# A change to a kernel

A Trainium2 kernel in raw Bass. Each change is traced through the code before it is run; then its result is given, and at the end why.

## The inputs

From the reference program:

~~~python
D_MODEL = 1024
BATCH = 1
SEQ = 256
DEPTH = 2
RET_WIDTH = D_MODEL // 2
RET_HEAD_DIM = 64
RET_HEADS = RET_WIDTH // RET_HEAD_DIM
DIFF_WIDTH = D_MODEL - RET_WIDTH
DIFF_HEAD_DIM = 64
DIFF_V_DIM = 2 * DIFF_HEAD_DIM
DIFF_HEADS = DIFF_WIDTH // DIFF_V_DIM
MIX_WIDTH = RET_WIDTH + DIFF_WIDTH
D_IN_PROJ = 4 * RET_WIDTH + 3 * DIFF_WIDTH
D_FF = -(-8 * D_MODEL // (3 * 256)) * 256
CHUNK = 128
Q_BLOCK = 128
EPS = 1e-6
CHUNK_2 = 64
HEAD_DIM = 64
NORM_EPS = 1e-6
A_HEADS = 4
A_W = A_HEADS * HEAD_DIM
A_LEFT_CHUNKS = 8
A_MAX_REL = 128
B_HEADS = 4
B_Q_LORA = 256
B_KV_LORA = 128
B_NOPE = 64
B_ROPE = 32
B_V = 64
ROPE_THETA = 10000.0
C_HEADS = 4
C_W = C_HEADS * HEAD_DIM
FORGET_BIAS_MEAN = 3.0
CONV_CH = 256
CONV_K = 31
N_BRANCH = 4
BRANCH_W = 256
D_FF_2 = 4 * D_MODEL
IN_SPLITS = (A_W, A_W, A_W,
             B_Q_LORA, B_KV_LORA, B_ROPE,
             C_W, C_W, C_W, C_HEADS,
             CONV_CH, CONV_CH)
IN_COLS = sum(IN_SPLITS)
_drawn_inputs = setup_inputs
def setup_inputs(seed=0):
    out = dict(first_inputs(seed))
    for name, value in second_inputs(seed + 1).items():
        if name != "x":
            out[name + "_2"] = value
    return out
def setup_inputs(seed=0):
    import zlib
    import numpy as np
    out = dict(_drawn_inputs(seed))
    spreads = {}
    factors = {'ret_norm_g': 4.038,
     'dq_norm_g': 3.789,
     'dk_norm_g': 3.652,
     'diff_norm_g': 3.439,
     'b_gate_2': 8.0,
     'rel_bias_2': 4.692,
     'g_q_lat_2': 8.0,
     'g_kv_lat_2': 7.835,
     'b_dw_2': 4.753,
     'g_conv_ln_2': 3.383,
     'b_conv_ln_2': 8.0}
    for name, (base, spread) in spreads.items():
        noise = np.random.default_rng([zlib.crc32(name.encode()), seed]).standard_normal(out[name].shape)
        drawn = base * np.exp(spread * noise) if base else spread * noise
        out[name] = __import__('jax').numpy.asarray(drawn.astype(out[name].dtype))
    for name, factor in factors.items():
        out[name] = (out[name] * factor).astype(out[name].dtype)
    return out
~~~

## The kernel

This version passes the check below. Parts that the changes do not touch are left out, as marked.

~~~python
from contextlib import ExitStack
import numpy as np
import concourse.bass as bass
from concourse import mybir
F32 = mybir.dt.float32
F32R = mybir.dt.float32r
I32 = mybir.dt.int32
ALU = mybir.AluOpType
ACT = mybir.ActivationFunctionType
AX = mybir.AxisListType
P = 128
SEQ = 256
R = SEQ // P
D = 1024
KT = D // P
DEPTH = 2
EPS = 1e-6
NB = 512
RING = 4
# ... lines 20 to 22 left out
RETW, HD = 512, 64
RH = RETW // HD
DH, DVD = 4, 128
# ... lines 26 to 28 left out
HALF = NB // 2
# ... lines 30 to 40 left out
UPS = FF2 // HALF
# ... lines 42 to 58 left out
C_ID, C_INV, C_NEG, C_LI, C_OML, C_POS, C_VEC, C_ROWS, C_HEAD = 0, 128, 144, 176, 178, 180, 182, 222, 350
# ... lines 60 to 76 left out
    for at, unit in ((C_MCH, 64), (C_MCA, 1)):
# ... lines 78 to 89 left out
S_X, S_XM, S_XR = 0, 4, 6
# ... lines 91 to 98 left out
STEPS_DVE1, STEPS_DVE2 = 27, 96
# ... lines 100 to 102 left out
class Place:
    def __init__(self, e):
        self.e, self.base, self.k = e, {}, {}
    def now(self, name):
        return self.base.get(name, 0) + self.k.get(name, 0)
    def next(self, name, n=1):
        self.k[name] = self.k.get(name, 0) + n
        return self.now(name)
    def index(self, name):
        return self.k.get(name, 0)
# ... lines 113 to 122 left out
    def layers(self, per, short=()):
# ... lines 124 to 132 left out
def build(nc, t, out):
    with ExitStack() as ctx:
        def sb(name, shape, dt=F32):
            return ctx.enter_context(nc.sbuf_tensor(name, shape, dt))
        def sem(name):
            return ctx.enter_context(nc.semaphore(name))
# ... lines 139 to 144 left out
        w_hi = sb("w_hi", [P, RING, 4, NB], F32R)
        w_lo = sb("w_lo", [P, RING, 4, NB], F32R)
# ... lines 147 to 179 left out
        decay = [decay01[:, h % 6] if h % 6 < 2 else
                 proj1[:, h // 2 - 1, DQ + (h % 2) * 2 * SEQ:DQ + (h % 2 + 1) * 2 * SEQ] for h in range(RH)]
        hid1T_hi = over("hid1T_hi", [P, FF1 // P, SEQ], 0, F32R)
        hid1T_lo = over("hid1T_lo", [P, FF1 // P, SEQ], 22, F32R)
# ... lines 184 to 212 left out
        hid2T_hi = over("hid2T_hi", [P, FF2 // P, SEQ], 0, F32R)
        hid2T_lo = over("hid2T_lo", [P, FF2 // P, SEQ], 32, F32R)
# ... lines 215 to 227 left out
        bank = [ctx.enter_context(nc.psum_tensor(f"bank{i}", [P, NB], F32)) for i in range(8)]
        acc, turn, score = [bank[0:2], bank[2:4]], bank[4:6], bank[6:8]
# ... lines 230 to 233 left out
        slab_in = [sem(f"slab_in{i}") for i in range(RING)]
        slab_rest_in = [sem(f"slab_rest_in{i}") for i in range(RING)]
# ... lines 236 to 245 left out
        lo_ready = sem("lo_ready")
        slab_used = sem("slab_used")
        acc_free = sem("acc_free")
        turned = sem("turned")
        turn_hi = sem("turn_hi")
        turn_free = sem("turn_free")
        scores = sem("scores")
        scores_out = sem("scores_out")
        soft_ready = sem("soft_ready")
        probs = sem("probs")
# ... lines 256 to 260 left out
        squares = sem("squares")
# ... lines 262 to 264 left out
        act_done = sem("act_done")
# ... lines 266 to 270 left out
        gated = sem("gated")
# ... lines 272 to 274 left out
        dve_step = sem("dve_step")
        pool_step = sem("pool_step")
        held = sem("held")
        layer_in = sem("layer_in")
        bgate_in = [sem(f"bgate_in{i}") for i in range(2)]
        cross_ready = sem("cross_ready")
# ... lines 281 to 286 stand in the diff
        gfin_in = sem("gfin_in")
        gained = sem("gained")
        out_ready = sem("out_ready")
        out_rest_ready = sem("out_rest_ready")
        out_done = sem("out_done")
        block = ctx.enter_context(nc.Block())
        def hold(e):
            e.sem_inc(held, 1)
        def rows_of(r):
            return slice(r * P, (r + 1) * P)
# ... lines 297 to 299 left out
        def _(sp):
# ... lines 301 to 304 left out
            def slab(*parts):
                assert len(parts) == 2
                sp.wait_ge(lo_ready, q.next("slab"))
                hold(sp)
                s = (q.index("slab") - 1) % RING
                for (dst, src), landed in zip(parts, (slab_in[s], slab_rest_in[s])):
                    sp.dma_start(dst(w_raw[:, s]), src).then_inc(landed, 16)
            def rows(w, k0, n, c0, cols):
                def part(a, b):
                    src = w[(k0 + a) * P:(k0 + b) * P, bass.ds(c0, cols)]
                    return lambda s: s[:, a:b, 0:cols], src.rearrange("(c p) n -> p c n", p=P)
                if n == 1:
                    h = cols // 2
                    src = w[k0 * P:(k0 + 1) * P, :]
# ... lines 319 to 321 left out
            def halves(w, k0, c0):
                src = w[k0 * P:(k0 + 4) * P, bass.ds(c0, HALF)]
                return src.rearrange("(c p) n -> p c n", p=P)
            for l in q.layers(dict(slab=len(KTS1))):
                w = {n: t[n][bass.ds(l, 1)].rearrange("o k n -> (o k) n")
                     for n in ("w_in", "w_out", "w_gate", "w_up", "w_down")}
                for k0 in (0, 4):
                    for n, c0 in enumerate(COLS1[:2]):
                        if (l, k0, n) == (0, 0, 0):
                            sp.wait_ge(lo_ready, q.next("slab"))
# ... lines 332 to 351 left out
            for l in q.layers(dict(slab=len(KTS2))):
# ... lines 353 to 381 left out
                for i in q.rounds(UPS // 4, dict(slab=4)):
                    for b in range(4):
                        src = w["w_up"][:, bass.ds(i * (2 * NB) + b * HALF, HALF)].rearrange("(c p) n -> p c n", p=P)
                        slab((lambda s: narrow(s)[:, 0:4, :], src[:, 0:4, :]),
                             (lambda s: narrow(s)[:, 4:8, :], src[:, 4:8, :]))
# ... lines 387 to 389 left out
            sp.wait_ge(acc_free, 2 + DEPTH * BLOCKS1 + DEPTH * BLOCKS2 - 1)
# ... lines 391 to 398 left out
        def _(pe):
            q = Place(pe)
            pe.sem_inc(slab_used, RING)
            def open_block():
                pe.wait_ge(acc_free, q.next("blk"))
                return acc[(q.index("blk") - 1) % 2]
            def read_out(blk):
                pe.wait_ge(acc_free, blk + 2)
            def slab_product(a, hi, lo, kts, cols, first, last, between=None):
                pe.wait_ge(lo_ready, q.next("slab") + RING)
                s = (q.index("slab") - 1) % RING
                for j, kt in enumerate(kts):
                    for r in range(R):
                        begin, end = first and j == 0, last and j == len(kts) - 1
                        o = a[r][:, 0:cols]
                        pe.matmul(o, hi[:, kt, rows_of(r)], w_hi[:, s, j, 0:cols], start=begin, stop=False)
                        pe.matmul(o, hi[:, kt, rows_of(r)], w_lo[:, s, j, 0:cols], start=False, stop=False)
                        mm = pe.matmul(o, lo[:, kt, rows_of(r)], w_hi[:, s, j, 0:cols], start=False, stop=end)
# ... lines 417 to 431 stand in the diff
                return (q.index("slab") - 1) % RING
            def half_product(a, s, js, kts, first=False, last=False):
                for j, kt in zip(js, kts):
                    for r in range(R):
                        begin, end = first and j == js[0], last and j == js[1]
                        pe.matmul(a[r][:, :], hT_hi[:, kt, rows_of(r)], w_hi[:, s, j, :], start=begin, stop=False)
                        pe.matmul(a[r][:, :], hT_hi[:, kt, rows_of(r)], w_lo[:, s, j, :], start=False, stop=False)
                        mm = pe.matmul(a[r][:, :], hT_lo[:, kt, rows_of(r)], w_hi[:, s, j, :], start=False, stop=end)
                return mm
            def wide_block(cols=NB):
                a = open_block()
                slab_product(a, hT_hi, hT_lo, range(0, 4), cols, True, False)
                slab_product(a, hT_hi, hT_lo, range(4, 8), cols, False, True)
            def turn_group(pieces, skip=0):
                pe.wait_ge(turn_free, q.next("turn"))
                b = turn[(q.index("turn") - 1) % 2]
                for src, col in pieces:
                    n, m = src.shape[0], src.shape[1]
                    tr = pe.transpose(b[0:m, col:col + n], src, ident[0:n, 0:n])
# ... lines 451 to 466 left out
            def first_block(product, cols=NB):
                all_turned()
                a, last = open_block(), q.now("blk") - 1
# ... lines 470 to 475 left out
            def first_pair(product, by_tiles=False):
                pe.wait_ge(turn_free, q.now("turn"))
                last, turned_to, a = q.now("blk"), q.now("turn"), [open_block()]
# ... lines 479 to 496 left out
            def score_bank():
                pe.wait_ge(scores_out, q.next("scores"))
# ... lines 499 to 510 left out
            pe.matmul(score[0][:, 0:2 * DEPTH], ones[0:HD, :], lprod[0:HD, :], start=True, stop=True).then_inc(lam_sums, 1)
# ... lines 512 to 514 left out
            for l in q.layers(dict(slab=len(KTS1), blk=BLOCKS1, turn=TURNS1, scores=16, dve=9)):
                projection = [q.now("blk") + n for n in range(len(COLS1) + 1)]
                group, item = {}, {}
                def diff_scores(h):
                    for m in range(2):
                        b = score_bank()
                        pe.wait_ge(turn_free, group["diff", h] + 2)
                        for r in range(R):
                            mm = pe.matmul(b[:, r * SEQ:(r + 1) * SEQ], qkT1[64 * m:64 * m + 64, h, rows_of(r)],
                                           qkT1[64 * m:64 * m + 64, h, SEQ:2 * SEQ], start=True, stop=True)
                        mm.then_inc(scores, 1)
# ... lines 526 to 529 left out
                def diff_values(h):
# ... lines 531 to 535 left out
                    for r in range(R):
                        for kt in range(R):
                            mm = pe.matmul(o[:, r * P:(r + 1) * P], combT1[:, h % 2, kt, rows_of(r)],
# ... lines 539 to 541 left out
                def ret_scores(h):
                    b, e, j = score_bank(), h % 2, h // 2
                    pe.wait_ge(turn_free, group["ret", j] + 2)
                    for st in range(R):
                        mm = pe.matmul(b[:, st * SEQ:(st + 1) * SEQ],
# ... lines 547 to 550 left out
                def ret_values(j):
# ... lines 552 to 555 left out
                    for e in range(2):
                        h = 2 * j + e
                        pe.wait_ge(scores_out, item[h] + 2)
                        for r in range(R):
                            for st in range(R):
                                mm = pe.matmul(o[:, r * P + e * HD:r * P + (e + 1) * HD],
# ... lines 562 to 564 left out
                    mm.then_inc(turned, 1)
# ... lines 566 to 634 left out
                half_product(a[0], s[0], (2, 3), (2, 3)).then_inc(slab_used, 1)
# ... lines 636 to 647 left out
                half_product(a[0], s[1], (2, 3), (6, 7), last=True).then_inc(slab_used, 1)
                half_product(a[1], s[3], (2, 3), (2, 3))
                turn_added()
                half_product(a[1], s[2], (2, 3), (6, 7), last=True).then_inc(slab_used, 2)
                def turn_hid1(blk):
                    read_out(blk)
                    turn_group([(hid1[:, r, c * P:(c + 1) * P], c * SEQ + r * P)
                                for c in range(2) for r in range(R)])
                first_block(slab_product)
# ... lines 657 to 660 left out
                earlier, last = q.now("turn"), q.now("blk")
                for b in range(2):
                    a = open_block()
                    for n in range(6):
                        kts = range(4 * n, min(4 * n + 4, FF1 // P))
                        if (b, n) == (0, 4):
# ... lines 667 to 673 stand in the diff
                            turn_added(skip=1)
            pe.wait_ge(consts_in, 16)
            for l in q.layers(dict(slab=len(KTS2), blk=BLOCKS2, turn=TURNS2, scores=12, pool=2, dve=6, hid=UPS,
                                          scaled=12, conv=1, out=3),
                              dict(turn=2)):
                projection = [q.now("blk") + n for n in range(len(COLS2) + 3)]
                group = {}
                def turn_head(g):
# ... lines 682 to 684 left out
                    elif g < 6:
# ... lines 686 to 690 left out
                def pair_scores(h):
                    pe.wait_ge(scores_out, q.now("scores") + 2)
                    pe.wait_ge(out_free, q.now("out") + 1)
                    pe.wait_ge(turn_free, group[h // 2] + 2)
                    q.next("scores", 2)
                    for at, n, cols in ((0, 0, P), (P, 2 * P, 2 * P)):
                        at_q = slice(0, P) if n == 0 else slice(P, 2 * P)
                        for e in range(2):
                            k = qkT2[e * HD:(e + 1) * HD, h // 2 % 3, :]
                            mm = pe.matmul(score[e][:, at:at + cols], k[:, at_q], k[:, 2 * P:2 * P + cols],
                                           start=True, stop=True)
                            if n:
                                mm.then_inc(scores, 1)
                def head_scores(h):
                    g = h - 2
                    pe.wait_ge(scores_out, q.next("scores") + 1)
# ... lines 707 to 709 left out
                    pe.matmul(b[:, P:3 * P], s[:, P:2 * P], s[:, 2 * P:4 * P], start=True, stop=True).then_inc(scores, 1)
# ... lines 711 to 714 left out
                def pair_values(h):
                    pe.wait_ge(turn_free, group["probs", h] + 2)
                    if h == 1:
                        pe.wait_ge(scores_out, q.now("scores") + 2)
# ... lines 719 to 730 left out
                    for kt, at, n in ((0, 0, SEQ), (1, 2 * P, P)):
                        for e in range(2):
                            mm = pe.matmul(score[1][e * HD:(e + 1) * HD, (c + 1) * SEQ - n:(c + 1) * SEQ],
                                           v(h - 1 + e, kt), softT2[:, e, at:at + n], start=kt == 0, stop=kt == 1)
                    if h % 4 == 3:
                        mm.then_inc(heads_out, 1)
# ... lines 737 to 843 left out
                def up_slab():
                    pe.wait_ge(lo_ready, q.next("slab") + RING)
                    return (q.index("slab") - 1) % RING
                def hidden(a, slab, kts):
                    hi, lo = narrow(w_hi[:, slab]), narrow(w_lo[:, slab])
                    for kt in kts:
                        for n in range(2):
# ... lines 851 to 853 left out
                            mm = pe.matmul(o[:, :], hi[:, kt, cols], hT[:, :, kt, :], start=kt == 0, stop=kt == KT - 1)
                            if not kt:
                                pe.matmul(o[:, 0:SEQ], lo[:, kt, cols], hT_hi[:, kt, :], start=False, stop=False)
                    if kt == KT - 1:
                        mm.then_inc(slab_used, 1)
# ... lines 859 to 862 left out
                last = q.now("blk")
                first = [(open_block(), up_slab())]
                hidden(*first[0], range(0, 4))
                read_out(last)
                turn_x(1)
                first.append((open_block(), up_slab()))
                hidden(*first[1], range(0, 4))
                for g in range(2):
                    pe.wait_ge(turn_free, q.now("turn") + 1 + g)
                    for opened in first:
                        hidden(*opened, range(4 + 2 * g, 6 + 2 * g))
                for _ in range(2):
                    hidden_block()
                for _i in q.rounds(UPS // 4 - 1, dict(slab=4, blk=4)):
                    for _ in range(4):
                        hidden_block()
                for b in range(2):
                    a = open_block()
# ... lines 881 to 890 stand in the diff
        def _(act):
            q = Place(act)
            act.dma_start(cst[:, 0:C_HEAD], t["consts"][:, 0:C_HEAD]).then_inc(ident_in, 16)
            for kt, landed in ((0, tile_in[0]), (2, tile_in[1]), (3, slab_rest_in[0])):
                act.dma_start(w_raw[:, 0, kt, :], t["w_in"][0, kt * P:(kt + 1) * P, COLS1[0]:COLS1[0] + NB]).then_inc(landed, 16)
            act.wait_ge(ident_in, 16)
            act.activation(small[:, B_DF:B_DF + 32], small[:, B_DF:B_DF + 32], ACT.Exp).then_inc(act_done, 1)
# ... lines 898 to 900 left out
            def split_hi(kts=4):
                s = q.index("slab") % RING
# ... lines 903 to 906 left out
                act.wait_ge(slab_used, q.now("slab"))
                act.copy(w_hi[:, s, 0:kts, :], w_raw[:, s, 0:kts, :]).then_inc(hi_ready, 1)
            def used(n):
                act.wait_ge(slab_used, q.next("used", n) + RING)
            def block_of():
                q.next("blk")
                return acc[(q.index("blk") - 1) % 2]
            def read_out(blk):
                act.wait_ge(acc_free, blk + 2)
# ... lines 916 to 920 left out
            def take_hi(dst):
                b = next_turn()
                n = dst.shape[1] * dst.shape[2]
                act.copy(dst, b[:, 0:n].rearrange("p (c n) -> p c n", n=SEQ)).then_inc(turn_hi, 1)
            def take_model(src_tiles, gain=None, skip=0):
# ... lines 926 to 929 left out
                ins.then_inc(turn_hi, 1)
            def table_of(function):
                act.activation(spare[:, :], cst[:, C_ID:C_ID + 1], function)
            def square_x(b):
                for r in range(R):
                    ins = act.activation(junk[:, :], x[:, r, b * NB:(b + 1) * NB], ACT.Square,
                                         accum_out=stat[:, S_X + 2 * b + r:S_X + 2 * b + r + 1])
                    step(ins) if r == 0 else ins.then_inc(squares, 1)
                act.wait_ge(squares, q.next("squares"))
# ... lines 939 to 952 left out
            rstd = [stat[:, S_XR + r:S_XR + r + 1] for r in range(R)]
# ... lines 954 to 968 left out
            act.activation(lam[:, 0:4], score[0][:, 0:4], ACT.Exp).then_inc(act_done, 1)
# ... lines 970 to 972 left out
            act.copy(w_hi[:, 1, 0:2, :], w_raw[:, 1, 0:2, :]).then_inc(second_hi, 1)
            act.wait_ge(slab_rest_in[1], q.now("in1"))
            act.copy(w_hi[:, 1, 2:4, :], w_raw[:, 1, 2:4, :]).then_inc(hi_ready, 1)
# ... lines 976 to 985 left out
            for l in q.layers(per1):
# ... lines 987 to 991 left out
                def take_proj(at, n, function=ACT.Copy):
                    used(n)
                    a = block_of()
                    act.wait_ge(acc_free, q.now("blk") + 1)
                    for r in range(R):
                        ins = act.activation(proj1[:, r, at:at + NB], a[r][:, :], function, scale=rstd[r])
                    ins.then_inc(acc_free, 1)
# ... lines 999 to 1150 left out
            per2 = dict(heads=3, slab=len(KTS2), used=len(KTS2), blk=BLOCKS2, turn=TURNS2, soft=12, act_job=1,
                        rstd=4, squares=5, conv=1, hid=UPS, step=STEPS_ACT2,
                        **{f"in{s}": 16 * len(KTS2) // RING for s in range(RING)})
            for l in q.layers(per2, dict(used=8, slab=AHEAD, turn=2, **{f"in{s}": 16 for s in range(AHEAD)})):
# ... lines 1155 to 1297 left out
                act.wait_ge(rstd_ready, q.next("rstd"))
# ... lines 1299 to 1317 left out
                def hidden_hi(at, j):
                    act.wait_ge(hid_ready, q.next("hid"))
                    act.copy(hid2T_hi[:, bass.ds(at, 2), :], sum2[j % 2][:, :, :]).then_inc(hid_hi, 1)
# ... lines 1321 to 1350 left out
            act.wait_ge(rstd_ready, q.next("rstd"))
            act.activation(outrow[:, 0, :], outrow[:, 0, :], ACT.Copy, scale=rstd[0]).then_inc(out_ready, 1)
            act.wait_ge(rstd_ready, q.next("rstd"))
            act.activation(outrow[:, 1, 0:NB], outrow[:, 1, 0:NB], ACT.Copy, scale=rstd[1]).then_inc(out_ready, 1)
# ... lines 1355 to 1358 left out
        def _(dve):
            q = Place(dve)
            dve.sem_inc(lo_ready, RING)
            dve.sem_inc(acc_free, 2)
# ... lines 1363 to 1368 left out
            def split_lo(kts=4):
                s = q.index("slab") % RING
                dve.wait_ge(hi_ready, q.next("slab"))
                dve.tensor_tensor(w_lo[:, s, 0:kts, :], w_raw[:, s, 0:kts, :],
                                  w_hi[:, s, 0:kts, :].bitcast(F32), ALU.subtract).then_inc(lo_ready, 1)
            def used(n):
                dve.wait_ge(slab_used, q.next("used", n) + RING)
            def block_of():
                q.next("blk")
                return acc[(q.index("blk") - 1) % 2]
# ... lines 1379 to 1383 left out
            def next_hi():
                q.next("turn")
                dve.wait_ge(turn_hi, q.next("turn_hi"))
                return turn[(q.index("turn") - 1) % 2]
            def take_lo(dst, hi):
                b = next_hi()
                n = dst.shape[1] * dst.shape[2]
                dve.tensor_tensor(dst, b[:, 0:n].rearrange("p (c n) -> p c n", n=SEQ), hi.bitcast(F32),
                                  ALU.subtract).then_inc(turn_free, 1)
            def lo_with_gain(lo, hi, src, gain):
                return dve.scalar_tensor_tensor(lo, src, gain, hi.bitcast(F32), ALU.mult, ALU.subtract)
            def take_model(tiles, gain, skip=0):
                b = next_hi()
                for j, kt in enumerate(tiles):
                    ins = lo_with_gain(hT_lo[:, kt, :], hT_hi[:, kt, :], b[:, j * SEQ:(j + 1) * SEQ],
                                       gcols[:, bass.ds(gain + kt, 1)])
                ins.then_inc(turn_free, 1 + skip)
                q.next("turn", skip)
            def add_x(b):
                a = block_of()
                for r in range(R):
# ... lines 1405 to 1410 stand in the diff
                dve.wait_ge(squares, q.next("squares", 2))
                step(dve.tensor_tensor(stat[:, S_XM:S_XM + 2], stat[:, S_X:S_X + 2], stat[:, S_X + 2:S_X + 4], ALU.add))
                mean(stat[:, S_XM:S_XM + 2], stat[:, S_XM:S_XM + 2], D)
            def take_x1(gain):
                take_model((4, 5), gain)
                take_model((6, 7), gain)
                mean_x()
            def added(b, gain, n=2):
# ... lines 1419 to 1422 left out
                add_x(b)
            def root():
                dve.wait_ge(rstd_ready, q.next("rstd"))
            def per_head(at, r, heads, width):
                return stat[:, at + r * heads:at + (r + 1) * heads].unsqueeze(2).to_broadcast([P, heads, width])
            rstd = [stat[:, S_XR + r:S_XR + r + 1] for r in range(R)]
# ... lines 1429 to 1448 left out
            slab_lo(0, slice(0, 1)).then_inc(lo_ready, 1)
            take_model((0, 1), 0)
            dve.wait_ge(first_hi, 2)
            slab_lo(0, slice(1, 2)).then_inc(first_lo, 1)
            take_model((2, 3), 0)
            dve.wait_ge(first_hi, 3)
            slab_lo(0, slice(2, 3)).then_inc(first_lo, 1)
            dve.wait_ge(hi_ready, q.next("slab"))
            slab_lo(0, slice(3, 4)).then_inc(first_lo, 1)
# ... lines 1458 to 1462 left out
            slab_lo(1, slice(0, 2))
            dve.wait_ge(hi_ready, q.next("slab"))
            slab_lo(1, slice(2, 4)).then_inc(lo_ready, 1)
            step(dve.scalar_tensor_tensor(red, turns, -parts[1], red, ALU.mult, ALU.add))
            step(dve.scalar_tensor_tensor(red, turns, -parts[2], red, ALU.mult, ALU.add))
# ... lines 1468 to 1470 left out
            dve.tensor_scalar(angles[:, 0], ropet[:, 3], -1.0, float(np.pi / 2), ALU.mult, ALU.add).then_inc(angles_in, 1)
            for _ in range(AHEAD - 2):
                split_lo()
            dve.wait_ge(act_done, q.next("act_done", 2))
            dve.tensor_scalar(small[:, B_DF:B_DF + 32], small[:, B_DF:B_DF + 32], -1.0, None,
                              ALU.mult).then_inc(decays_in, 1)
            step(dve.tensor_tensor(lam[:, 0:DEPTH], lam[:, 0:DEPTH], lam[:, DEPTH:2 * DEPTH], ALU.subtract))
            step(dve.tensor_tensor(lam[:, 0:DEPTH], lam[:, 0:DEPTH], cst[:, C_LI:C_LI + DEPTH], ALU.add))
            step(dve.tensor_scalar(lam[:, 0:DEPTH], lam[:, 0:DEPTH], -1.0, None, ALU.mult))
# ... lines 1480 to 1486 stand in the diff
                        split_lo(next(ahead))
                def soften(h):
                    for m in range(2):
                        dve.wait_ge(scores, q.next("scores"))
                        slope = 2.0 ** (-8.0 * (h + 1) / DH)
                        dve.scalar_tensor_tensor(soft1[:, h % 2, m, :], cst[:, C_DA:C_DA + R * SEQ],
                                                 -slope * HD ** 0.5, score[m][:, :], ALU.mult, ALU.add
                                                 ).then_inc(scores_out, 1)
                    dve.wait_ge(scores_out, q.now("scores") + 2)
# ... lines 1496 to 1498 left out
                    dve.tensor_scalar(stat[:, at:at + 4], stat[:, at:at + 4], -HD ** -0.5, None,
                                      ALU.mult).then_inc(soft_ready, 1)
                def combine(h):
                    dve.wait_ge(probs, q.next("probs"))
# ... lines 1503 to 1514 left out
                def retain(heads):
                    for h in heads:
                        dve.wait_ge(scores, q.next("scores"))
                        dve.wait_ge(decay_ready, q.next("decay"))
# ... lines 1519 to 1523 left out
                def means(at, src, heads, d):
                    dve.wait_ge(squares, q.next("squares"))
# ... lines 1526 to 1535 left out
                def ret_half(c):
                    root()
                    dve.wait_ge(gated, q.next("gated"))
                    over_rms(mixed1[:, :, c * HALF:(c + 1) * HALF], proj1[:, :, RG + c * HALF:RG + (c + 1) * HALF],
                             S_OR + 8 * c, 4, HD).then_inc(dve_ready, 1)
# ... lines 1541 to 1548 left out
                def norm_heads(n):
                    root()
                    v = proj1[:, :, (DQ, DK)[n]:(DQ, DK)[n] + 512]
                    over_rms(v, v, S_QR + 16 * n, 8, HD).then_inc(dve_ready, 1)
# ... lines 1553 to 1586 left out
                over_rms(v, v, S_PR, DH, DVD).then_inc(dve_ready, 1)
# ... lines 1588 to 1609 left out
                def up():
                    used(2)
                    a = block_of()
                    dve.wait_ge(act_done, q.next("act_done"))
                    for r in range(R):
                        ins = dve.scalar_tensor_tensor(hid1[:, r, :], a[r][:, HALF:NB], rstd[r], gate1[:, r, :],
                                                       ALU.mult, ALU.mult)
                    ins.then_inc(acc_free, 1)
# ... lines 1618 to 1620 left out
                for i in q.rounds(5, dict(loop4, turn=2, turn_hi=2, act_done=2)):
                    for j in range(2):
                        up()
                        split_lo()
                        split_lo()
                        take_lo(hid1T_lo[:, bass.ds(i * 4 + 2 * j, 2), :], hid1T_hi[:, bass.ds(i * 4 + 2 * j, 2), :])
                for _ in range(20):
                    next(ahead)
                up()
# ... lines 1630 to 1644 stand in the diff
                def splits(n):
                    for _ in range(n):
                        split_lo(next(ahead))
                projection = [q.now("blk") + n for n in range(len(COLS2) + 3)]
                done = q.now("act_done")
                q.next("act_done", 2 + 2 * NBR)
# ... lines 1651 to 1653 left out
                def soften(h):
                    dve.wait_ge(scores, q.next("scores"))
                    bias = abias[:, h, :] if h < 4 else cst[:, C_MCA:C_MCA + 384] if h < 8 else cst[:, C_MCH:C_MCH + 384]
                    dve.scalar_tensor_tensor(soft2[:, h % 2, :], score[h % 2 if h < 4 else 0][:, 0:384],
                                             HD ** -0.5 if h < 8 else BQD ** -0.5, bias, ALU.mult, ALU.add
                                             ).then_inc(scores_out, 1)
                    dve.wait_ge(scores_out, q.now("scores") + 2)
# ... lines 1661 to 1664 left out
                def scale_probs(h):
                    dve.wait_ge(probs, q.next("probs"))
# ... lines 1667 to 1675 left out
                def latents():
                    dve.wait_ge(squares, q.next("squares"))
# ... lines 1678 to 1688 left out
                def heads(first, end):
                    for h in range(first, end + 2):
# ... lines 1691 to 1701 left out
                        if h == end + 1 == 5:
                            dve.wait_ge(acc_free, projection[5] + 2)
# ... lines 1704 to 1710 left out
                def side():
                    dve.wait_ge(act_done, done + 1)
                    dve.scalar_tensor_tensor(p_conv[:, :, 0:256], p_conv[:, :, 256:512], 1.0, p_conv[:, :, 0:256],
                                             ALU.add, ALU.mult).then_inc(dve_ready, 1)
# ... lines 1715 to 1733 left out
                    dve.tensor_scalar(cka[:, :, :, HD + 1], sums, -HD ** 0.5, None, ALU.mult).then_inc(turn_free, 1)
                    one = cst[:, C_ONE:C_ONE + 8].rearrange("p (r h) -> p r h", r=R)
                    dve.tensor_copy(cka[:, :, :, HD], one)
                    dve.tensor_copy(cqa[:, :, :, HD + 1], one).then_inc(dve_ready, 1)
# ... lines 1738 to 1756 left out
                    dve.tensor_scalar(stat[:, S_VR:S_VR + 2], stat[:, S_MV:S_MV + 4].rearrange("p (r n) -> p r n", n=2)[:, :, 1],
                                      EPS, None, ALU.add).then_inc(mean_ready, 1)
# ... lines 1759 to 1764 left out
                    dve.tensor_tensor(branch[:, :, :], branch[:, :, :], rows3[2], ALU.add).then_inc(conv_in, 1)
# ... lines 1766 to 1773 left out
                def taps():
                    for k in range(TAPS):
                        for c in range(2):
                            w = ccols[:, bass.ds(l * 65 + 2 * k + c, 1)]
                            src = uT[:, c, k:k + SEQ]
# ... lines 1779 to 1796 left out
                def gate(u):
                    used(2)
                    a = block_of()
                    dve.wait_ge(acc_free, q.now("blk") + 1)
# ... lines 1801 to 1804 left out
                    ins.then_inc(acc_free, 1)
                def branch_product(u, gates):
                    used(1)
                    a = block_of()
                    dve.wait_ge(act_done, done + 2 + gates)
# ... lines 1810 to 1813 left out
                    ins.then_inc(acc_free, 1)
                    if u >= 2:
                        dve.wait_ge(acc_free, q.now("blk") + 2)
# ... lines 1817 to 1831 left out
                for s in range(40):
# ... lines 1833 to 1847 left out
                    if s == 10:
                        dve.wait_ge(act_done, done + 2)
# ... lines 1850 to 1852 left out
                def hidden_sum(j):
                    used(1)
                    a = block_of()
                    dve.wait_ge(cross_ready, q.next("hid"))
                    for n in range(2):
                        ins = dve.tensor_tensor(sum2[j % 2][:, n, :], a[n][:, 0:SEQ], cross2[:, n, :], ALU.add)
                    ins.then_inc(acc_free, 1)
                    dve.wait_ge(acc_free, q.now("blk") + 2)
                    dve.scalar_tensor_tensor(sum2[j % 2][:, :, :], sum2[j % 2][:, :, :], 0.0, sum2[j % 2][:, :, :],
                                             ALU.max, ALU.mult).then_inc(hid_ready, 1)
                def hidden_lo(at, j):
# ... lines 1864 to 1873 stand in the diff
                    for j in range(4):
                        hidden_sum(j)
                        split_lo()
                        hidden_lo(i * 8 + 2 * j, j)
                for _ in range(UPS):
                    next(ahead)
# ... lines 1880 to 1883 left out
                a = block_of()
                add_row(a, 0, 0)
                add_row(a, 0, 1).then_inc(acc_free, 1)
# ... lines 1887 to 1891 left out
                a = block_of()
                dve.wait_ge(row_out, q.next("row"))
                add_row(a, 1, 0).then_inc(row_added, 1)
                used(8)
                add_row(a, 1, 1).then_inc(acc_free, 1)
            dve.wait_ge(squares, q.next("squares"))
            step(dve.tensor_scalar(stat[:, S_XM:S_XM + 2], stat[:, S_X:S_X + 2], 1.0 / D, EPS, ALU.mult, ALU.add))
            for r in range(R):
                dve.wait_ge(row_squares, r + 1)
                dve.scalar_tensor_tensor(stat[:, S_XM + r:S_XM + r + 1], stat[:, S_X + 2 + r:S_X + 3 + r], 1.0 / D,
                                         stat[:, S_XM + r:S_XM + r + 1], ALU.mult, ALU.add).then_inc(mean_ready, 1)
# ... lines 1903 to 1906 left out
            dve.wait_ge(rstd_ready, q.next("rstd", 2))
            dve.tensor_scalar(outrow[:, 1, NB:D], outrow[:, 1, NB:D], rstd[1], None, ALU.mult).then_inc(out_rest_ready, 1)
        @block.gpsimd
        def _(pool):
# ... lines 1911 to 1914 left out
            half = cst[:, C_NEG:C_NEG + 32]
            def root(dst, src, n):
                pool.wait_ge(mean_ready, q.next("mean"))
                pool.tensor_tensor(dst, src, half[:, 0:n], ALU.pow).then_inc(rstd_ready, 1)
# ... lines 1919 to 1924 left out
            for l in q.layers(dict(mean=7, outputs=2, decay=RH, blk=BLOCKS1, step=STEPS_POOL1)):
                def diagonals(heads):
                    for h in heads:
                        pool.wait_ge(decay_arg, q.next("decay"))
# ... lines 1929 to 1936 left out
                def gate_half(c):
# ... lines 1938 to 1940 left out
                    pool.tensor_tensor(v, v, mixed1[:, :, c * HALF:(c + 1) * HALF], ALU.mult).then_inc(gated, 1)
# ... lines 1942 to 1945 left out
                pool.wait_ge(acc_free, q.now("blk") + 7 + 2)
# ... lines 1947 to 1951 left out
            for l in q.layers(dict(mean=4, blk=BLOCKS2, step=STEPS_POOL2)):
                root_x()
                pool.wait_ge(acc_free, q.next("blk", 5) + 2)
# ... lines 1955 to 1972 left out
                pool.wait_ge(acc_free, q.next("blk", 3) + 2)
# ... lines 1974 to 2021 left out
~~~

## The check

Each version is built for the chip and then run in the instruction-level simulator with its race detector on. The run must end, and the outputs must be finite and agree with the reference within bounds. A version can fail by a data race, a semaphore race, a deadlock, NaN or inf, wrong values, a read of memory that it has not written, or a refusal by the build. The simulator fills memory that was never written with NaN and refuses most reads of bytes that still belong to an earlier tile. The race detector takes semaphore waits and drains, with what follows from them, as order. Queue order serves between TensorE's matmuls and transposes, except in the row-tile case below; on another engine it does not order a compute instruction's write after an earlier compute instruction's read, whatever the distance. It also counts as data races, when nothing orders them, two engines on one PSUM bank and 32-partition quadrant, reads included; two matmuls from different row tiles of one tiling mode into one bank and quadrant; and two Pool instructions in which different Q7 cores both read or both write the same 16 partitions, the cores being counted from each operand's start partition. A wait on an engine's compute instruction covers its earlier compute instructions. Most reads of SBUF or PSUM bytes last written under another tensor's name are refused, padding included.

## Change 1, to the kernel above

~~~diff
--- before.py
+++ after.py
@@ -281,6 +281,7 @@
         hid_ready = sem("hid_ready")
         hid_hi = sem("hid_hi")
         hid_lo = sem("hid_lo")
+        half_added = sem("half_added")
         row_out = sem("row_out")
         row_added = sem("row_added")
         row_squares = sem("row_squares")
@@ -417,15 +418,31 @@
                     if between:
                         between(j)
                 mm.then_inc(slab_used, 1)
+            def by_row_halves(banks, stationary, moving, begin, end):
+                for c in range(2):
+                    at = slice(c * HD, (c + 1) * HD)
+                    mm = pe.matmul(banks[c][:, :], stationary[at, :], moving[at, :], start=begin[c], stop=end)
+                return mm
+            def halved_product(a, hi, lo, kts, first, opens, last, between=None):
+                pe.wait_ge(lo_ready, q.next("slab") + RING)
+                s = (q.index("slab") - 1) % RING
+                for j, kt in enumerate(kts):
+                    for r in range(R):
+                        banks, end = (a[r], score[r]), last and j == len(kts) - 1
+                        begin = (first and j == 0, opens and j == 0)
+                        by_row_halves(banks, hi[:, kt, rows_of(r)], w_hi[:, s, j, :], begin, False)
+                        by_row_halves(banks, hi[:, kt, rows_of(r)], w_lo[:, s, j, :], (False, False), False)
+                        mm = by_row_halves(banks, lo[:, kt, rows_of(r)], w_hi[:, s, j, :], (False, False), end)
+                mm.then_inc(slab_used, 1)
             def rows_in_turn(a, hi, lo, kts):
                 pe.wait_ge(lo_ready, q.next("slab") + RING)
                 s = (q.index("slab") - 1) % RING
                 for r in range(R):
                     for j, kt in enumerate(kts):
-                        pe.matmul(a[r][:, :], hi[:, kt, rows_of(r)], w_hi[:, s, j, :], start=False, stop=False)
-                        pe.matmul(a[r][:, :], hi[:, kt, rows_of(r)], w_lo[:, s, j, :], start=False, stop=False)
-                        mm = pe.matmul(a[r][:, :], lo[:, kt, rows_of(r)], w_hi[:, s, j, :], start=False,
-                                       stop=j == len(kts) - 1)
+                        banks, end = (a[r], score[r]), j == len(kts) - 1
+                        by_row_halves(banks, hi[:, kt, rows_of(r)], w_hi[:, s, j, :], (False, False), False)
+                        by_row_halves(banks, hi[:, kt, rows_of(r)], w_lo[:, s, j, :], (False, False), False)
+                        mm = by_row_halves(banks, lo[:, kt, rows_of(r)], w_hi[:, s, j, :], (False, False), end)
                     mm.then_inc((row_out, slab_used)[r], 1)
             def take_slab():
                 pe.wait_ge(lo_ready, q.next("slab") + RING)
@@ -667,7 +684,12 @@
                             pe.wait_ge(turn_free, earlier + 2)
                         if (b, n) == (0, 5):
                             all_turned()
-                        slab_product(a, hid1T_hi, hid1T_lo, kts, NB, n == 0, n == 5)
+                        if b == 0 or n > 1:
+                            if (b, n) == (1, 2):
+                                read_out(q.now("blk") - 1)
+                            halved_product(a, hid1T_hi, hid1T_lo, kts, n == 0, n == 2 * b, n == 5)
+                        else:
+                            slab_product(a, hid1T_hi, hid1T_lo, kts, NB, n == 0, False)
                         if (b, n) == (0, 0):
                             turn_hid1(last)
                         if b == 1 and n == 1:
@@ -881,10 +903,15 @@
                     for n in range(8):
                         if b == 0:
                             pe.wait_ge(hid_lo, q.next("hid", 2))
+                        kts = range(4 * n, 4 * n + 4)
                         if (b, n) == (1, 7):
-                            rows_in_turn(a, hid2T_hi, hid2T_lo, range(28, 32))
+                            rows_in_turn(a, hid2T_hi, hid2T_lo, kts)
+                        elif b == 0 or n > 1:
+                            if (b, n) == (1, 2):
+                                read_out(q.now("blk") - 1)
+                            halved_product(a, hid2T_hi, hid2T_lo, kts, n == 0, n == 2 * b, n == 7)
                         else:
-                            slab_product(a, hid2T_hi, hid2T_lo, range(4 * n, 4 * n + 4), NB, n == 0, n == 7)
+                            slab_product(a, hid2T_hi, hid2T_lo, kts, NB, n == 0, False)
                         if b == 1 and n == 1 and l < DEPTH - 1:
                             turn_added()
         @block.scalar
@@ -1405,6 +1432,16 @@
                     ins = dve.tensor_tensor(x[:, r, b * NB:(b + 1) * NB], x[:, r, b * NB:(b + 1) * NB],
                                             a[r][:, :], ALU.add)
                 ins.then_inc(acc_free, 1)
+            def add_halves(b):
+                a = block_of()
+                for r in range(R):
+                    dve.tensor_tensor(x[:, r, b * NB:(b + 1) * NB], x[:, r, b * NB:(b + 1) * NB],
+                                      score[r][:, :], ALU.add).then_inc(half_added, 1)
+                for r in range(R):
+                    dve.wait_ge(half_added, q.next("half"))
+                    ins = dve.tensor_tensor(x[:, r, b * NB:(b + 1) * NB], x[:, r, b * NB:(b + 1) * NB],
+                                            a[r][:, :], ALU.add)
+                ins.then_inc(acc_free, 1)
             def mean(dst, src, n):
                 dve.tensor_scalar(dst, src, 1.0 / n, EPS, ALU.mult, ALU.add).then_inc(mean_ready, 1)
             def mean_x():
@@ -1480,7 +1517,7 @@
             loop4 = dict(slab=4, used=4, blk=2)
             for l in q.layers(dict(slab=len(KTS1), used=len(KTS1), blk=BLOCKS1, turn=TURNS1,
                                           turn_hi=4 + 4 + 11 + 4, squares=9, rstd=7, act_done=11, scores=16,
-                                          decay=RH, probs=DH, gated=2, step=STEPS_DVE1)):
+                                          decay=RH, probs=DH, gated=2, half=4, step=STEPS_DVE1)):
                 ahead = iter(KTS1[AHEAD:] + KTS1[:AHEAD])
                 def splits(n):
                     for _ in range(n):
@@ -1630,15 +1667,15 @@
                 take_lo(hid1T_lo[:, 20:22, :], hid1T_hi[:, 20:22, :])
                 splits(7)
                 used(6)
-                add_x(0)
+                add_halves(0)
                 splits(1)
                 take_model((0, 1), l * 16 + 16)
                 take_model((2, 3), l * 16 + 16, skip=1)
                 splits(4)
                 used(6)
-                add_x(1)
+                add_halves(1)
             for l in q.layers(dict(slab=len(KTS2), used=len(KTS2), row=1, blk=BLOCKS2, turn=TURNS2,
-                                          turn_hi=2 + 1 + 4 + 4 + 4, squares=5, rstd=4, act_done=10, hid=UPS, scores=12,
+                                          turn_hi=2 + 1 + 4 + 4 + 4, half=4, squares=5, rstd=4, act_done=10, hid=UPS, scores=12,
                                           probs=12, branch_hi=3, layer_in=64, bgate0=64, bgate1=64, step=STEPS_DVE2),
                               dict(slab=AHEAD, turn=2, turn_hi=2)):
                 ahead = iter(KTS2[AHEAD:] + KTS2[:AHEAD])
@@ -1864,10 +1901,14 @@
                     dve.wait_ge(hid_hi, q.now("hid"))
                     dve.tensor_tensor(hid2T_lo[:, bass.ds(at, 2), :], sum2[j % 2][:, :, :],
                                       hid2T_hi[:, bass.ds(at, 2), :].bitcast(F32), ALU.subtract).then_inc(hid_lo, 1)
-                def add_row(a, b, r):
-                    return dve.scalar_tensor_tensor(x[:, r, b * NB:(b + 1) * NB], a[r][:, :],
+                def add_scaled(src, b, r):
+                    return dve.scalar_tensor_tensor(x[:, r, b * NB:(b + 1) * NB], src[r][:, :],
                                                     stat[:, S_X2 + r:S_X2 + r + 1],
                                                     x[:, r, b * NB:(b + 1) * NB], ALU.mult, ALU.add)
+                def add_row(a, b, r):
+                    add_scaled(score, b, r).then_inc(half_added, 1)
+                    dve.wait_ge(half_added, q.next("half"))
+                    return add_scaled(a, b, r)
                 splits(1)
                 hold(dve)
                 for i in q.rounds(UPS // 4, dict(loop4, blk=4, hid=4)):
~~~

### Trace

1. Hunks in order.
   - New semaphore `half_added`.
   - New PE helpers `by_row_halves` and `halved_product`. `rows_in_turn` now writes `a[r]` and `score[r]` (banks 6 and 7).
   - FF1 down product: b=0 entirely, and b=1 from n=2, go through `halved_product`, with `read_out(q.now("blk") - 1)` at (1, 2).
   - FF2 down product: the same, with n=7 of b=1 still in `rows_in_turn`.
   - DVE `add_halves`, adding `score[r]` and then `a[r]` to `x`.
   - `half=4` in the two DVE layer dicts.
   - `add_x(0)` and `add_x(1)` become `add_halves`.
   - `add_row` is built from two `add_scaled`.

2. Operands. `at = slice(c * HD, (c + 1) * HD)` gives partitions 0-63 and 64-127. The stationary operand is [64, 128], the moving one [64, 512], and the output [128, 512] F32 is one whole 2 KiB bank. The start partitions 0 and 64 are legal row positions by the Trainium skill's TensorE page. `w_hi[:, s, j, :]` is [128, 512]. Both halves together cover the 128 contraction rows exactly once. The three products hi·hi, hi·lo and lo·hi are all kept.

3. Question: do two row tiles meet in one bank? For r=0, c=0 goes to `a[0]` and c=1 to bank 6; for r=1, `a[1]` and bank 7. Within a slab, `a[r]` only sees row tile 0 and `score[r]` only row tile 64, so successive writes to a bank are in one row tile and queue order serves. In b=1 the full-height products of n=0 and 1 write `a[r]` before row tile 0 does. Those are another tiling mode, and the 128-row instruction covers the same rows. This is not a pair of different row tiles of one mode.

4. Start flags. b=0, n=0: `first` True and `opens` is 0 == 0, so both banks start at j=0 on the hi·hi product. b=0, n=3: both False. b=1, n=0: `slab_product` starts `a[r]`. b=1, n=2: `begin` is (False, True), so `a[r]` goes on and `score[r]` starts. b=1, n=7 in FF2: False for both, accumulating into the opened banks. M=128, so each start clears all four quadrants of its bank. No stale scores survive in bank 6 or 7.

5. Stop flags and tails. FF1 n=5 has `kts` 20 and 21, so end is True at j=1. FF2 b=0 ends at n=7, j=3. `rows_in_turn` ends at j=3 for each r. The `slab_product` calls in b=1 pass last=False, and the later halves close `a[r]`. Each bank receives its end.

6. Completion. `mm.then_inc(slab_used, 1)` hangs on the c=1 matmul of the last product, after the c=0 one. So `used(6)` covers banks `a[r]` and `score[r]` alike. The `row_out` increment for r=0 likewise covers `a[0]` and bank 6, while PE goes on to `a[1]` and bank 7, so the DVE read of row 0 meets no PE write.

7. Question: can b=1 overwrite `score` before b=0 is read? Call the b=1 block number N. `open_block` waits for `acc_free` >= N, which shows only that block N-2 was read. At n=2 `read_out(N-1)` waits for N-1+2 = N+1. Two increments are initial and each block read adds one, so N+1 means block N-1, the b=0 block, was read. Its increment is on the last `a[r]` add in `add_halves`, or on `add_row(a, 0, 1)`, both after the `score` reads on DVE. n=0 and 1 do not touch `score`. The overwrite is held.

8. Question: does that wait close a cycle? DVE in FF1 runs `splits(7)`, `used(6)`, `add_halves(0)`. This needs the six b=0 slabs, which PE finishes before n=0 of b=1. Nothing in `add_halves` waits on PE. `splits(4)` and the second `used(6)` come afterwards. PE's b=1, n=0 and 1 need splits that DVE runs in its own order as before. In FF2 the line with the first `used` is left out, but `a = block_of()` with the b=0 adds precedes `row_out`, which is the b=1 wait. No printed cycle.

9. Question: who held `score` before b=0? In the first kind it held scores that DVE read in `soften` and `retain`, before the probabilities and decayed products that feed the output product and then `x`. In the second it held scores and the `pair_values` output, which feed the branches and then `x`. The FFN input comes from `x`, through PE waits on `turn_free` and, in FF2, `hid_lo`. Every such read therefore precedes by data. Lines 737 to 843 are left out and may use the banks in other ways; the printed lines show nothing left unread.

10. Who uses `score` next? `diff_scores` waits for `group["diff", h] + 2` and `pair_scores` for `group[h // 2] + 2`, turns made from projections of the new `x`. The projections open more than two blocks, and `open_block` then needs the b=1 `acc_free` increment, which follows the DVE reads of `score`. The new row tile in the same bank is ordered through DVE.

11. `half_added`. Only DVE increments it. First layer, `add_halves(0)`: increments to 1 and 2, waits for 1 and then 2; `add_halves(1)`: 3 and 4. That is four per layer, equal to `half=4`. FF2: four `add_row` calls, each one increment and one wait, four again. With DEPTH 2 the total is 16. The wait for r=0 can be met only by the first increment or later ones of the same in-order engine.

12. DVE hazards on `x`. The Trainium skill's VectorE page warns that a same-engine read after write is not safe without a semaphore. The second add of row r reads what the first wrote, and the wait for its own increment stands between: k=1 for row 0, k=2 for row 1. It also orders the in-place write after the earlier read. Each instruction has one PSUM input and one from SBUF, so the one-PSUM-input rule holds.

13. `add_row` scales both halves by the same `stat` column, so scale·(top + bottom) is kept. The returned instruction is the second add, so `row_added` and `acc_free` signal the finished row. The first `x` write comes at the same point after `used` or `row_out` as before, so other engines' earlier reads of `x` are covered by the same waits.

14. Weighing. No fault followed from the printed lines. The riskiest new access is the reopening of `score` at (1, 2), closed by `read_out(q.now("blk") - 1)`; next is the second add on `x`, closed by `dve.wait_ge(half_added, q.next("half"))`. What remains is the left-out use of banks 6 and 7 and the change of tiling mode on `a[r]`. The version is expected to pass.

Verdict before the run: it passes the check (chance of passing: 83 in 100).

### Result

The version passed the check. It also gave the right result on a Trainium2 chip.

## Why change 1 passed

A near version failed with a data race:

~~~text
PsumBankConflict: PSUM bank conflict (core 0): PE WRITE(bank0) and the earlier PE WRITE(bank0) both use PSUM bank 0, partitions 0-31, and nothing orders them: the earlier instruction is PE instruction #1189 and engine PE is only synchronized with PE instructions through #1136. PSUM collision: two Tensor Engine matmuls from different row tiles (stationary operands at SBUF partitions 0 and 64, tiling mode 64x128) write the same PSUM bank quadrant (partitions 0-127 and 0-127) without ordering. The PE array runs different row tiles of one tiling mode concurrently; on trn2 this is NRT error 1004 (PSUM_COLLISION) at 4 or more fp32 columns per matmul and silently wrong sums at 1-2 columns.
[cut]
~~~

From that version to this one (the hunks that bear on the fault; 6 others are left out):

~~~diff
--- before.py
+++ after.py
@@ -405,12 +406,5 @@
             def read_out(blk):
                 pe.wait_ge(acc_free, blk + 2)
-            def in_halves(o, stationary, moving, start, stop):
-                for c in range(2):
-                    at = slice(c * (P // 2), (c + 1) * (P // 2))
-                    mm = pe.matmul(o, stationary[at, :], moving[at, :], start=start, stop=stop)
-                return mm
-            def whole(o, stationary, moving, start, stop):
-                return pe.matmul(o, stationary, moving, start=start, stop=stop)
-            def slab_product(a, hi, lo, kts, cols, first, last, between=None, mm_of=whole):
+            def slab_product(a, hi, lo, kts, cols, first, last, between=None):
                 pe.wait_ge(lo_ready, q.next("slab") + RING)
                 s = (q.index("slab") - 1) % RING
@@ -419,9 +413,25 @@
                         begin, end = first and j == 0, last and j == len(kts) - 1
                         o = a[r][:, 0:cols]
-                        mm_of(o, hi[:, kt, rows_of(r)], w_hi[:, s, j, 0:cols], begin, False)
-                        mm_of(o, hi[:, kt, rows_of(r)], w_lo[:, s, j, 0:cols], False, False)
-                        mm = mm_of(o, lo[:, kt, rows_of(r)], w_hi[:, s, j, 0:cols], False, end)
+                        pe.matmul(o, hi[:, kt, rows_of(r)], w_hi[:, s, j, 0:cols], start=begin, stop=False)
+                        pe.matmul(o, hi[:, kt, rows_of(r)], w_lo[:, s, j, 0:cols], start=False, stop=False)
+                        mm = pe.matmul(o, lo[:, kt, rows_of(r)], w_hi[:, s, j, 0:cols], start=False, stop=end)
                     if between:
                         between(j)
+                mm.then_inc(slab_used, 1)
+            def by_row_halves(banks, stationary, moving, begin, end):
+                for c in range(2):
+                    at = slice(c * HD, (c + 1) * HD)
+                    mm = pe.matmul(banks[c][:, :], stationary[at, :], moving[at, :], start=begin[c], stop=end)
+                return mm
+            def halved_product(a, hi, lo, kts, first, opens, last, between=None):
+                pe.wait_ge(lo_ready, q.next("slab") + RING)
+                s = (q.index("slab") - 1) % RING
+                for j, kt in enumerate(kts):
+                    for r in range(R):
+                        banks, end = (a[r], score[r]), last and j == len(kts) - 1
+                        begin = (first and j == 0, opens and j == 0)
+                        by_row_halves(banks, hi[:, kt, rows_of(r)], w_hi[:, s, j, :], begin, False)
+                        by_row_halves(banks, hi[:, kt, rows_of(r)], w_lo[:, s, j, :], (False, False), False)
+                        mm = by_row_halves(banks, lo[:, kt, rows_of(r)], w_hi[:, s, j, :], (False, False), end)
                 mm.then_inc(slab_used, 1)
             def rows_in_turn(a, hi, lo, kts):
@@ -430,7 +440,8 @@
                 for r in range(R):
                     for j, kt in enumerate(kts):
-                        in_halves(a[r][:, :], hi[:, kt, rows_of(r)], w_hi[:, s, j, :], False, False)
-                        in_halves(a[r][:, :], hi[:, kt, rows_of(r)], w_lo[:, s, j, :], False, False)
-                        mm = in_halves(a[r][:, :], lo[:, kt, rows_of(r)], w_hi[:, s, j, :], False, j == len(kts) - 1)
+                        banks, end = (a[r], score[r]), j == len(kts) - 1
+                        by_row_halves(banks, hi[:, kt, rows_of(r)], w_hi[:, s, j, :], (False, False), False)
+                        by_row_halves(banks, hi[:, kt, rows_of(r)], w_lo[:, s, j, :], (False, False), False)
+                        mm = by_row_halves(banks, lo[:, kt, rows_of(r)], w_hi[:, s, j, :], (False, False), end)
                     mm.then_inc((row_out, slab_used)[r], 1)
             def take_slab():
@@ -674,5 +685,10 @@
                         if (b, n) == (0, 5):
                             all_turned()
-                        slab_product(a, hid1T_hi, hid1T_lo, kts, NB, n == 0, n == 5, mm_of=in_halves)
+                        if b == 0 or n > 1:
+                            if (b, n) == (1, 2):
+                                read_out(q.now("blk") - 1)
+                            halved_product(a, hid1T_hi, hid1T_lo, kts, n == 0, n == 2 * b, n == 5)
+                        else:
+                            slab_product(a, hid1T_hi, hid1T_lo, kts, NB, n == 0, False)
                         if (b, n) == (0, 0):
                             turn_hid1(last)
@@ -888,9 +904,13 @@
                         if b == 0:
                             pe.wait_ge(hid_lo, q.next("hid", 2))
+                        kts = range(4 * n, 4 * n + 4)
                         if (b, n) == (1, 7):
-                            rows_in_turn(a, hid2T_hi, hid2T_lo, range(28, 32))
+                            rows_in_turn(a, hid2T_hi, hid2T_lo, kts)
+                        elif b == 0 or n > 1:
+                            if (b, n) == (1, 2):
+                                read_out(q.now("blk") - 1)
+                            halved_product(a, hid2T_hi, hid2T_lo, kts, n == 0, n == 2 * b, n == 7)
                         else:
-                            slab_product(a, hid2T_hi, hid2T_lo, range(4 * n, 4 * n + 4), NB, n == 0, n == 7,
-                                         mm_of=in_halves)
+                            slab_product(a, hid2T_hi, hid2T_lo, kts, NB, n == 0, False)
                         if b == 1 and n == 1 and l < DEPTH - 1:
                             turn_added()
~~~

The place most likely to break is PSUM. All of each down product but the first two slabs of b=1 is split into stationary halves at SBUF partitions 0 and 64, which are two row tiles of one tiling mode. The check statement and the skill's PSUM page give the rule: two matmuls from different row tiles of one tiling mode into one bank and quadrant collide, and queue order does not serve there.

What keeps it right is `banks, end = (a[r], score[r])` with `banks[c][:, :]`. Row tile 0 always writes `a[r]` and row tile 64 always writes bank 6 or 7, so the halves never share a bank.

The near version shows what that prevents. Its `in_halves(o, ...)` sent both halves to the same `o`. The message reports two PE writes to bank 0, with operands at partitions 0 and 64 and nothing ordering them. It names no source line; the pair is likely from `slab_product(..., mm_of=in_halves)`.

A second bank brings further duties, and the code meets them. `begin[1]` opens `score[r]` on its first write of each block (`opens` is `n == 2 * b`). `read_out(q.now("blk") - 1)` holds the b=1 reuse of `score` until DVE has read the b=0 half. `dve.wait_ge(half_added, q.next("half"))` separates the two adds into `x`. No run shows these three removed: not run.

The trace in hindsight. The forecast was right. Step 3 decided it: one row tile per bank, exactly what the near version lacked. Steps 4 and 7 settle the new bank's opening and reuse. Recounted: for b=1 block N, `blk + 2` is N+1, which is two initial increments plus N-1 blocks read; `half_added` reaches 16, four per layer over two layers of each kind. Steps 8 and 9 rested partly on left-out lines (the first `used` of the second product; the other uses of banks 6 and 7). The simulator pass settles both for the checker; the stated chip run shows a right result there. The doubt in step 14 about the change of tiling mode on `a[r]` is settled the same way.

To carry over. When a contraction is split into stationary halves at different start partitions, check that each row tile has its own PSUM bank, or that a wait or drain orders their writes where they share a bank and quadrant. Then check that the added bank is opened by its own start, read before reuse, and summed with a wait between the two adds.
